# A change to a kernel

A Trainium2 kernel in raw Bass. Each change is traced through the code before it is run; then its result is given, and at the end why.

## The inputs

From the reference program:

~~~python
D_MODEL = 1024
BATCH = 1
SEQ = 256
DEPTH = 2
MEM_LEN = 256
A_HEADS = 4
A_HEAD_DIM = 64
A_WIDTH = A_HEADS * A_HEAD_DIM
CHUNK = 128
MLA_HEADS = 8
MLA_NOPE = 64
MLA_ROPE = 32
MLA_V = 64
Q_LORA = 256
KV_LORA = 128
MLA_WIDTH = MLA_HEADS * MLA_V
Q_BLOCK = 128
ROPE_BASE = 10000.0
C_WIDTH = 256
CONV_W = 3
D_WIDTH = 256
POOL_WINDOWS = (2, 4, 8, 16)
D_GROUP = D_WIDTH // len(POOL_WINDOWS)
MIX_WIDTH = A_WIDTH + MLA_WIDTH + C_WIDTH + D_WIDTH
P_A = 2 * A_WIDTH
P_B = Q_LORA + KV_LORA + MLA_ROPE
P_C = 3 * C_WIDTH
P_D = D_WIDTH
P_IN = P_A + P_B + P_C + P_D
X_HEADS = 4
X_HEAD_DIM = D_MODEL // X_HEADS
N_EXPERTS = 16
N_GROUPS = 4
EXPERTS_PER_GROUP = N_EXPERTS // N_GROUPS
TOP_K = 2
D_FF_EXPERT = 256
ALPHA = (2 * DEPTH) ** 0.25
BETA = (8 * DEPTH) ** -0.25
EPS = 1e-6
kernel_name = "hybrid_headgroup_deepnorm_moe_trunk"
~~~

The reference program's inputs, by name, type and shape:

~~~text
x: float32 [1, 256, 1024]
mem: float32 [1, 256, 1024]
positions: int32 [1, 256]
w_in: float32 [2, 1024, 1952]
gmlp_v_norm_g: float32 [2, 256]
gmlp_w_s: float32 [2, 4, 128, 128]
gmlp_b_s: float32 [2, 4, 128]
mla_q_norm_g: float32 [2, 256]
mla_w_uq: float32 [2, 256, 768]
mla_kv_norm_g: float32 [2, 128]
mla_w_ukv: float32 [2, 128, 1024]
conv_w: float32 [2, 3, 256]
pool_w: float32 [2, 4, 64, 64]
pool_scale: float32 [2, 256]
w_out: float32 [2, 1280, 1024]
ln1_g: float32 [2, 1024]
ln1_b: float32 [2, 1024]
xattn_wq: float32 [2, 1024, 1024]
xattn_wk: float32 [2, 1024, 1024]
xattn_wv: float32 [2, 1024, 1024]
xattn_wo: float32 [2, 1024, 1024]
ln2_g: float32 [2, 1024]
ln2_b: float32 [2, 1024]
router_w: float32 [1024, 16]
router_b: float32 [16]
moe_w_gate: float32 [2, 16, 1024, 256]
moe_w_up: float32 [2, 16, 1024, 256]
moe_w_down: float32 [2, 16, 256, 1024]
ln3_g: float32 [2, 1024]
ln3_b: float32 [2, 1024]
~~~

## The kernel

This version passes the check below. Parts that the changes do not touch are left out, as marked.

~~~python
from contextlib import ExitStack
import numpy as np
import concourse.bass as bass
from concourse import mybir
F32 = mybir.dt.float32
F32R = mybir.dt.float32r
BF16 = mybir.dt.bfloat16
I32 = mybir.dt.int32
ALU = mybir.AluOpType
ACT = mybir.ActivationFunctionType
AX_X = mybir.AxisListType.X
P = 128
CHUNK = 128
A_HEADS, A_DIM = 4, 64
MLA_HEADS, NOPE, ROPE, MLA_V = 8, 64, 32, 64
ROPE_BASE = 10000.0
POOL_WINDOWS = (2, 4, 8, 16)
PAD = max(POOL_WINDOWS)
CONV_W = 3
X_HEADS = 4
N_GROUPS, PER_GROUP = 4, 4
EPS = 1e-6
MLA_SCALE = float(NOPE + ROPE) ** -0.5
GELU_CUBIC = 0.044715
GELU_SCALE = float(np.sqrt(2.0 / np.pi))
MASKED = -1e30
TWO_PI = 2.0 * np.pi
TURN_HI = float(np.float32(6.28125))
TURN_MID = float(np.float32(np.round((TWO_PI - 6.28125) * 2.0**21) / 2.0**21))
TURN_LO = float(np.float32(TWO_PI - TURN_HI - TURN_MID))
ROUND_MAGIC = 1.5 * 2.0**23
PI_BELOW = 3.1415925
RAW_SLOTS = 6
SPLIT_SLOTS = 2
IN_UNITS = ["cq", "ckv", "v", "u", "b", "c", "h", "d"]
U_K = len(IN_UNITS)
K_EARLY = 3
U_OUT = U_K + K_EARLY
OUT_CHUNKS = [(6, 2), (0, 2), (8, 2), (2, 2), (4, 1), (5, 1)]
U_K_LATE = U_OUT + len(OUT_CHUNKS)
K_UNITS = [U_K, U_K + 1, U_K + 2, U_K_LATE]
U_V = U_K_LATE + 1
U_Q = U_V + 4
U_O = U_Q + 4
U_MOE = U_O + 4
def ring_jobs():
    jobs = [(f"xa{i}", "dve") for i in range(4)]
    jobs += [("cq", "act"), ("ckv", "dve"), ("v", "act"), ("ssq", "dve"), ("ssk", "dve"), ("u", "act"),
             ("rb0", "dve"), ("b", "act")]
    jobs += [("qn0", "act"), ("qn1", "act"), ("qr", "dve"), ("qrs", "dve"), ("kn0", "act"), ("kn1", "act"),
             ("vv0", "act"), ("vv1", "act")]
    jobs += [("s0", "act"), ("s1", "act"), ("c", "act"), ("s2", "act"), ("s3", "act"), ("wst", "act"), ("h", "act"),
             ("pt0", "act"), ("pt1", "act"), ("s4", "act"), ("s5", "act"), ("d", "act")]
    jobs += [(f"mt{i}", "dve") for i in range(4)]
    jobs += [("pv0", "dve"), ("xk0", "act"), ("mix", "dve"), ("pt2", "act"), ("pt3", "act"), ("s6", "act"),
             ("s7", "act"), ("xk1", "act"), ("pv1", "dve"), ("pt4", "act"), ("pt5", "act"), ("xk2", "act"),
             ("yd", "dve"), ("pv2", "dve"), ("pt6", "act"), ("pt7", "act"), ("pv3", "dve"), ("xk3", "act")]
    jobs += [(f"xb{i}", "dve") for i in range(4)]
    jobs += [(f"xq{i}", "act") for i in range(4)]
    jobs += [(f"cs{i}", "act") for i in range(4)]
    jobs += [("cpt0", "act")]
    for i in range(4):
        jobs += ([(f"cpt{i + 1}", "act")] if i < 3 else []) + [(f"cpv{i}", "act")]
    jobs += [(f"xc{i}", "dve") for i in range(4)]
    jobs += [("rt0", "act"), ("rt1", "act")]
    jobs += [(f"gb{i}", "act") for i in range(8)]
    return jobs
def hybrid_trunk_kernel(nc, x, mem, positions, w_in, gmlp_v_norm_g, gmlp_w_s, gmlp_b_s, mla_q_norm_g,
                        mla_w_uq, mla_kv_norm_g, mla_w_ukv, conv_w, pool_w, pool_scale, w_out, ln1_g,
                        ln1_b, xattn_wq, xattn_wk, xattn_wv, xattn_wo, ln2_g, ln2_b, router_w, router_b,
                        moe_w_gate, moe_w_up, moe_w_down, ln3_g, ln3_b, rope_freq, rope_sign, pool_inv, pair_order, out):
    _, SEQ, D = x.shape
    DEPTH = w_in.shape[0]
    E = router_w.shape[1]
    T = SEQ // P
    DC = D // P
    MIX = w_out.shape[1]
    YC = MIX // P
    FF = moe_w_gate.shape[3]
    QL = mla_w_uq.shape[1]
    ALPHA = float((2 * DEPTH) ** 0.25)
    assert T == 2 and DC == 8 and YC == 10 and FF == 256 and E == 16 and QL == 256
    UNITS = U_MOE + 3 * E
    JOBS = ring_jobs()
    MISC = len(JOBS)
    while MISC % 4:
        raise AssertionError(f"{MISC} ring jobs: the banks must come round with the layer")
    INDEX = {name: i for i, (name, _) in enumerate(JOBS)}
    unit_jobs = set(IN_UNITS) | {f"xk{i}" for i in range(4)} | {f"xq{i}" for i in range(4)}
    ACT_LAYER = sum(by == "act" for _, by in JOBS)
    DVE_LAYER = sum(by == "dve" for _, by in JOBS) + 2 * E
    MISC_LAYER = sum(n not in unit_jobs for n, _ in JOBS)
    PRO = 1
    def emptied(name, l):
        i = INDEX[name]
        by = JOBS[i][1]
        n = sum(b == by for _, b in JOBS[:i + 1])
        return (l * ACT_LAYER + n) if by == "act" else (l * DVE_LAYER + n + PRO)
    def misc_done(name, l):
        return l * MISC_LAYER + sum(n not in unit_jobs for n, _ in JOBS[:INDEX[name] + 1]) + PRO
    def used(u, l):
        return l * UNITS + (u + 1 + SPLIT_SLOTS)
    def split(u, l):
        return l * UNITS + (u + 1 + RAW_SLOTS)
    with ExitStack() as ctx:
        def sb(name, shape, dt=F32):
            return ctx.enter_context(nc.sbuf_tensor(name, shape, dt))
        def sem(name):
            return ctx.enter_context(nc.semaphore(name))
# ... lines 110 to 112 left out
        X = sb("X", [P, T, D])
# ... lines 114 to 152 left out
        before = sb("before", [P, P])
# ... lines 154 to 157 left out
        ARENA = -(-nc.sbuf_base // 32) * 32
        arena = sb("arena", [P, 11632])
        def rounded(name, off, *shape):
            return nc.alloc_sbuf_tensor_at(name, [P, *shape], F32R, offset=ARENA + 4 * off)
        def at(off, *shape):
            n = int(np.prod(shape))
            v = arena[:, off:off + n]
            if len(shape) == 2:
                v = v.rearrange("p (a b) -> p a b", a=shape[0])
            return v
# ... lines 168 to 212 left out
        ring = ctx.enter_context(nc.psum_tensor("ring", [P, 4, 512], F32))
        quad = ctx.enter_context(nc.psum_tensor("quad", [P, 4, 512], F32))
        def bank(name):
            return ring[:, INDEX[name] % 4, :]
        def to_slot(t):
            return (y_hi, y_lo)[t][:, 8:10, :].rearrange("p a b -> p (a b)")
        def gather_bank(pair, r):
            return ring[:, r % (2 if pair else 4), :]
        def bank2(name):
            return bank(name).rearrange("p (a b) -> p a b", a=2)
        raw_full = [sem(f"raw_full{i}") for i in range(RAW_SLOTS)]
        hi_done = sem("hi_done")
        split_done = sem("split_done")
        unit_used = sem("unit_used")
        misc_ready = sem("misc_ready")
        act_emptied = sem("act_emptied")
        dve_emptied = sem("dve_emptied")
        quad_free = sem("quad_free")
        quad_v = sem("quad_v")
        ident_ready = sem("ident_ready")
        sp_passed = sem("sp_passed")
        pe_passed = sem("pe_passed")
        act_passed = sem("act_passed")
        xhi_done = sem("xhi_done")
        start_full = sem("start_full")
        pre_full = sem("pre_full")
        rw_full = sem("rw_full")
        const_full = sem("const_full")
        small_full = sem("small_full")
        ln_full = sem("ln_full")
        ln_read = sem("ln_read")
        ln_var = sem("ln_var")
        ln_rstd = sem("ln_rstd")
        x_ready = sem("x_ready")
        ws_masked = sem("ws_masked")
        sq_ready = sem("sq_ready")
        wuq_ready = sem("wuq_ready")
        ms_ready = sem("ms_ready")
        rs_ready = sem("rs_ready")
        cn_ready = sem("cn_ready")
        vms_ready = sem("vms_ready")
        vrs_ready = sem("vrs_ready")
        gelu_arg = sem("gelu_arg")
        gelu_tanh = sem("gelu_tanh")
        v_ready = sem("v_ready")
        rope_ready = sem("rope_ready")
        max_ready = sem("max_ready")
        probs_ready = sem("probs_ready")
        pooled = sem("pooled")
        y_ready = sem("y_ready")
        mem_full = sem("mem_full")
        quad_ready = sem("quad_ready")
        xmax_ready = sem("xmax_ready")
        xprobs_ready = sem("xprobs_ready")
        gates_ready = sem("gates_ready")
        xn_hi_done = sem("xn_hi_done")
        xn_lo_done = sem("xn_lo_done")
        member_ready = sem("member_ready")
# ... lines 271 to 292 left out
        STEPS = (E - 2) // 2
        def gate_unit(k):
            return U_MOE + (2 * k if k < 2 else 3 * k - 2)
        def up_unit(k):
            return U_MOE + (1 if k == 0 else 3 * k)
        def down_unit(k):
            return U_MOE + 3 * k + 5 if k < E - 2 else UNITS - E + k
        def slot(u):
            return u % SPLIT_SLOTS if u < U_MOE else (u - U_MOE + 2) % 3
        def slot_before(u):
            return u - (SPLIT_SLOTS if u < U_MOE else 3)
        def unit_slot(u, part, n):
            k = slot(u)
            return (w_third[part][:, 0:n] if k == 2 else (w_hi, w_lo)[part][:, k, 0:n])
        KV_COLS = 192
        KV_PIECES = ((slice(0, 160), slice(0, 160)), (slice(160, 176), slice(144, 160)), (slice(176, 192), slice(128, 144)))
        def kv_views(dst):
            return (dst[:, 1 % SPLIT_SLOTS, 0:DC * KV_COLS].rearrange("p (k n) -> p k n", k=DC),
                    raw[:, 1 % RAW_SLOTS, 0:DC * 160].rearrange("p (k n) -> p k n", k=DC))
        @block.sync
        def _(sp):
            def load(u, l, src, shape, i=0):
                sp.wait_ge(split_done, split(u, l) - RAW_SLOTS + i)
                sp.sem_inc(sp_passed, 1)
                n = int(np.prod(shape))
                dst = raw[:, u % RAW_SLOTS, 0:n].rearrange("p (a b) -> p a b", a=shape[0])
                sp.dma_start(dst, src).then_inc(raw_full[u % RAW_SLOTS], 16)
            def by_columns(w, c0, n):
                return w[:, c0:c0 + n].rearrange("(p c) n -> p c n", c=DC)
            def expert(l, e, what, u, i):
                if what == "d":
                    load(u, l, moe_w_down[l, e].rearrange("(c p) n -> p c n", p=P), (2, D), i)
                else:
                    w = moe_w_gate if what == "g" else moe_w_up
                    load(u, l, w[l, e].rearrange("(p c) n -> p c n", c=DC), (DC, FF), i)
# ... lines 328 to 367 left out
        SMALL_LAYER = 16 * 17
# ... lines 369 to 410 left out
                def load_ln(g, b, n):
                    if n:
                        pool.wait_ge(ln_read, 2 * T * n)
                    pool.dma_start(ln_w[:, 0, :], g.partition_broadcast(P)).then_inc(ln_full, 16)
                    pool.dma_start(ln_w[:, 1, :], b.partition_broadcast(P)).then_inc(ln_full, 16)
                def ln_power(n):
                    for t in range(T):
                        pool.wait_ge(ln_var, n * T + t + 1)
                        nc.gpsimd.tensor_tensor(lr[:, t:t + 1], lv[:, t:t + 1], minus_half[:, 0:1],
                                                ALU.pow).then_inc(ln_rstd, 1)
# ... lines 421 to 441 left out
        DVE_AHEAD = DVE_LAYER - 2 * E + PRO
        @block.scalar
        def _(act):
            def hi(u, l, n, i=0):
                turns = l * (UNITS // RAW_SLOTS * 16) + (u // RAW_SLOTS + 1) * 16
                if not isinstance(i, int):
                    turns = turns + i * 16
                act.wait_ge(raw_full[u % RAW_SLOTS], turns)
                act.wait_ge(unit_used, used(slot_before(u), l) + (i * 6 if not isinstance(i, int) else 0))
                for a in range(2):
                    s = slice(a * n // 2, (a + 1) * n // 2)
                    nc.scalar.copy(unit_slot(u, 0, n)[:, s], raw[:, u % RAW_SLOTS, s]).then_inc(hi_done, 1)
            def hi_rotary(l):
                act.wait_ge(raw_full[1], l * (UNITS // RAW_SLOTS * 16) + 16)
                act.wait_ge(unit_used, used(1 - SPLIT_SLOTS, l))
                h, r = kv_views(w_hi)
                for d, sl in KV_PIECES:
                    nc.scalar.copy(h[:, :, d], r[:, :, sl])
                act.drain().then_inc(hi_done, 1)
                act.drain().then_inc(hi_done, 1)
            def move(name, l, dst, src, scale=1.0, unit=None):
                if unit is None:
                    act.wait_ge(misc_ready, misc_done(name, l))
                else:
                    act.wait_ge(unit_used, used(unit, l))
                nc.scalar.activation(dst, src, ACT.Copy, scale=scale).then_inc(act_emptied, 1)
            def x_high(name, l):
                for j in range(4):
                    act.wait_ge(misc_ready, misc_done(f"{name}{j}", l))
                    t, c = j // 2, 4 * (j % 2)
                    nc.scalar.copy(x_hi[:, c:c + 4, t * P:(t + 1) * P],
                                   bank(f"{name}{j}").rearrange("p (a b) -> p a b", a=4)).then_inc(xhi_done, 1)
            def exps(h, l):
                act.wait_ge(max_ready, l * MLA_HEADS + (h + 1))
                if h >= 4:
                    act.wait_ge(misc_ready, misc_done(f"pt{h - 4}", l))
                p = bank(f"s{h}")
                nc.scalar.activation(probs[:, h % 4, 0:128], p[:, 0:128], ACT.Exp, bias=smax[:, h, 0:1],
                                     accum_out=ssum[:, h, 0:1])
                nc.scalar.activation(probs[:, h % 4, 128:384], p[:, 128:384], ACT.Exp, bias=smax[:, h, 1:2],
                                     accum_out=ssum[:, h, 1:2])
                act.drain().then_inc(act_emptied, 1)
            def probs_t(h, l):
                if h >= 2:
                    act.wait_ge(misc_ready, misc_done(f"pv{h // 2 - 1}", l))
                move(f"pt{h}", l, probsT[:, h % 2, :], bank(f"pt{h}")[:, 0:384])
            def gelu_t(n, l):
                act.wait_ge(gelu_arg, l * 2 + (n + 1))
                nc.scalar.activation(th, gt, ACT.Tanh, scale=GELU_SCALE).then_inc(gelu_tanh, 1)
# ... lines 491 to 498 left out
            NORMAL = 2048
            size = {1: DC * 160, U_OUT + 4: D, U_OUT + 5: D}
            with act.Fori(0, DEPTH) as l:
                def ahead(u):
                    hi(u + SPLIT_SLOTS, l, size.get(u + SPLIT_SLOTS, NORMAL))
# ... lines 504 to 539 left out
                def keys(i):
                    move(f"xk{i}", l, kT[:, 2 * i:2 * i + 2, :], bank2(f"xk{i}"), unit=K_UNITS[i])
                    ahead(K_UNITS[i])
# ... lines 543 to 546 left out
                exps(7, l)
                keys(1)
                probs_t(4, l)
                probs_t(5, l)
                keys(2)
                ahead(U_OUT)
                probs_t(6, l)
                probs_t(7, l)
                for u in range(U_OUT + 1, U_OUT + len(OUT_CHUNKS)):
                    ahead(u)
                keys(3)
                for i in range(3):
                    ahead(U_V + i)
                x_high("xb", l)
                ahead(U_V + 3)
                for t in range(T):
                    for a in range(2):
                        last = nc.scalar.copy(xv[:, t, 512 * a:512 * a + 512], quad[:, 2 * t + a, :])
                last.then_inc(quad_v, 1)
                for i in range(4):
                    move(f"xq{i}", l, qT[:, 2 * i:2 * i + 2, :], bank2(f"xq{i}"), scale=256.0 ** -0.5, unit=U_Q + i)
                    ahead(U_Q + i)
                for h in range(X_HEADS):
                    act.wait_ge(xmax_ready, l * X_HEADS + (h + 1))
                    for t in range(T):
                        nc.scalar.activation(xprobs[:, h, 256 * t:256 * t + 256],
                                             bank(f"cs{h}")[:, 256 * t:256 * t + 256], ACT.Exp,
                                             bias=smax[:, h, t:t + 1], accum_out=ssum[:, h, t:t + 1])
                    act.drain().then_inc(act_emptied, 1)
                def x_probs_t(h):
                    if h >= 2:
                        act.wait_ge(misc_ready, misc_done(f"cpv{h - 2}", l))
                    move(f"cpt{h}", l, xprobsT[:, h % 2, :], bank(f"cpt{h}"))
                x_probs_t(0)
                for h in range(X_HEADS):
                    if h + 1 < X_HEADS:
                        x_probs_t(h + 1)
# ... lines 584 to 592 left out
                nc.scalar.activation(rt[:, 1], bank("rt1")[:, 0:SEQ].rearrange("p (t e) -> p t e", t=T)[:, :, 0:E],
                                     ACT.Exp, scale=-1.0).then_inc(act_emptied, 1)
                for t in range(T):
                    last = nc.scalar.copy(xn_hi[:, t], X[:, t, :].rearrange("p (q c) -> p c q", c=DC))
                last.then_inc(xn_hi_done, 1)
                def tanh(dst, src, g_unit, i=0):
                    act.wait_ge(unit_used, used(g_unit, l) + i)
                    nc.scalar.activation(dst, src, ACT.Tanh, scale=0.5).then_inc(moe_tanh, 1)
                act.wait_ge(fits_ready, l + 1)
                act.sem_inc(act_passed, 1)
                with act.If(act.value_load(fits[0:1, 0:1], min_val=0, max_val=1)):
                    act.sem_inc(act_emptied, 8)
                    def gather_high(pair):
                        for r in range(4):
                            act.wait_ge(gathered, l * 8 + (4 * pair + r + 1))
                            nc.scalar.copy(x_hi[:, 2 * r:2 * r + 2, :],
                                           gather_bank(pair, r).rearrange("p (a b) -> p a b", a=2)).then_inc(gath_hi, 1)
                    def turned_high(k):
                        act.wait_ge(turned, l * E + (k + 1))
                        nc.scalar.copy(y_hi[:, k % 2, :], ring[:, 1, FF:2 * FF]).then_inc(turned_hi, 1)
                    def out_high(g):
                        act.wait_ge(half_out, l * N_GROUPS + (g + 1))
                        for a in range(2):
                            if a:
                                act.wait_ge(unit_used, used(down_unit(PER_GROUP * g + PER_GROUP - 1), l))
                            nc.scalar.copy(y_hi[:, 2 + 2 * a:4 + 2 * a, :],
                                           ring[:, 2 + a, :].rearrange("p (a b) -> p a b", a=2)).then_inc(out_hi, 1)
                    gather_high(0)
                    tanh(s_th[:, 0, :], ring[:, 0, 0:FF], gate_unit(0))
                    act.wait_ge(to_token_done, l + 1)
                    for a in range(2):
                        last = nc.scalar.copy(to_token[:, 2 * a:2 * a + 2, :],
                                              ring[:, 2 + a, :].rearrange("p (a b) -> p a b", a=2))
                    last.then_inc(to_token_moved, 1)
                    for k in range(1, E):
                        if k == E // 2:
# ... lines 629 to 638 left out
                with act.Else():
# ... lines 640 to 643 left out
                    def step(k, i, e):
                        hi(up_unit(k), l, NORMAL, i)
                        act.wait_ge(dve_emptied, l * DVE_LAYER + e * 2 + (DVE_AHEAD + 2 * k - 1))
                        tanh(m_th, ring[:, 2 * (k % 2), :], gate_unit(k), i if isinstance(i, int) else i * 6)
                        hi(up_unit(k) + 1, l, NORMAL, i)
                        hi(up_unit(k) + 2, l, NORMAL, i)
# ... lines 650 to 658 left out
        def _(dve):
            def lo(u, l, n, i=0):
                for a in range(2):
                    c = l * (2 * UNITS) + (2 * u + a + 1)
                    dve.wait_ge(hi_done, c + i * 12 if not isinstance(i, int) else c)
                    s = slice(a * n // 2, (a + 1) * n // 2)
                    last = nc.vector.tensor_tensor(unit_slot(u, 1, n)[:, s], raw[:, u % RAW_SLOTS, s],
                                                   unit_slot(u, 0, n)[:, s].bitcast(F32), ALU.subtract)
                last.then_inc(split_done, 1)
            def lo_rotary(l):
                dve.wait_ge(hi_done, l * (2 * UNITS) + 4)
                w, r = kv_views(w_lo)
                h, _ = kv_views(w_hi)
                for d, sl in KV_PIECES:
                    nc.vector.tensor_tensor(w[:, :, d], r[:, :, sl], h[:, :, d].bitcast(F32), ALU.subtract)
                dve.drain().then_inc(split_done, 1)
            def x_low(name, l, n):
                for j in range(4):
                    dve.wait_ge(xhi_done, l * 16 + (4 * n + j + 1))
                    t, c = j // 2, 4 * (j % 2)
                    s = (slice(None), slice(c, c + 4), slice(t * P, (t + 1) * P))
                    nc.vector.tensor_tensor(x_lo[s], bank(f"{name}{j}").rearrange("p (a b) -> p a b", a=4),
                                            x_hi[s].bitcast(F32), ALU.subtract).then_inc(dve_emptied, 1)
            def split_y(c, n, src):
                nc.vector.tensor_copy(y_hi[:, c:c + n, :], src)
                dve.drain()
                nc.vector.tensor_tensor(y_lo[:, c:c + n, :], src, y_hi[:, c:c + n, :].bitcast(F32),
                                        ALU.subtract).then_inc(y_ready, 1)
                dve.drain()
            def gelu_poly(z):
                nc.vector.tensor_tensor(gt, z, z, ALU.mult)
                dve.drain()
                nc.vector.tensor_scalar(gt, gt, GELU_CUBIC, 1.0, ALU.mult, ALU.add)
                dve.drain()
                nc.vector.tensor_tensor(gt, gt, z, ALU.mult).then_inc(gelu_arg, 1)
            def gelu_end(z, n, l):
                dve.wait_ge(gelu_tanh, l * 2 + (n + 1))
                nc.vector.scalar_tensor_tensor(z, th, 1.0, z, ALU.add, ALU.mult)
                dve.drain()
            def head_max(h, l):
                dve.wait_ge(misc_ready, misc_done(f"s{h}", l))
                p = bank(f"s{h}")
                b = p[:, 0:384]
                diag = bass.AP(b.tensor, b.offset, [list(b.ap[0]), [256, 2], [1, 128]])
                mask = bass.AP(causal[:].tensor, 0, [list(causal[:].ap[0]), [0, 2], [1, 128]])
                nc.vector.tensor_tensor(diag, diag, mask, ALU.add)
                dve.drain()
                nc.vector.tensor_reduce(smax[:, h, 0:1], p[:, 0:128], AX_X, ALU.max, negate=True)
                nc.vector.tensor_reduce(smax[:, h, 1:2], p[:, 128:384], AX_X, ALU.max, negate=True)
                dve.drain().then_inc(max_ready, 1)
            def head_norm(h, l):
                dve.wait_ge(act_emptied, emptied(f"s{h}", l))
                nc.vector.reciprocal(srec[:, h, :], ssum[:, h, :])
                dve.drain()
                nc.vector.tensor_scalar(probs[:, h % 4, 0:128], probs[:, h % 4, 0:128], srec[:, h, 0:1], None, ALU.mult)
                nc.vector.tensor_scalar(probs[:, h % 4, 128:384], probs[:, h % 4, 128:384], srec[:, h, 1:2], None,
                                        ALU.mult)
                dve.drain().then_inc(probs_ready, 1)
            def layer_norm(n, l, done, count, meanwhile=(None, None)):
                def add(t):
                    for a in range(2):
                        s = slice(512 * a, 512 * a + 512)
                        nc.vector.scalar_tensor_tensor(X[:, t, s], X[:, t, s], ALPHA, quad[:, 2 * t + a, :],
                                                       ALU.mult, ALU.add)
                    dve.drain().then_inc(quad_free, 1)
                def stats(t):
                    for a in range(2):
                        nc.vector.bn_stats(bn[:, t, a, :], X[:, t, 512 * a:512 * a + 512])
                    dve.drain()
                    nc.vector.bn_aggr(mv[:, t, :], bn[:, t].rearrange("p a b -> p (a b)"))
                    dve.drain()
                    nc.vector.tensor_scalar(lv[:, t:t + 1], mv[:, t, 1:2], EPS, None,
                                            ALU.add).then_inc(ln_var, 1)
                def affine(t):
                    dve.wait_ge(ln_rstd, l * (3 * T) + (n * T + t + 1))
                    nc.vector.scalar_tensor_tensor(X[:, t, :], X[:, t, :], mv[:, t, 0:1], ln_w[:, 0, :],
                                                   ALU.subtract, ALU.mult).then_inc(ln_read, 1)
                    dve.drain()
                    nc.vector.scalar_tensor_tensor(X[:, t, :], X[:, t, :], lr[:, t:t + 1], ln_w[:, 1, :],
                                                   ALU.mult, ALU.add).then_inc(ln_read, 1)
                    dve.drain().then_inc(x_ready, 1)
# ... lines 740 to 782 left out
            NORMAL = 2048
            size = {1: DC * 160, U_OUT + 4: D, U_OUT + 5: D}
            with dve.Fori(0, DEPTH) as l:
                def split_pair(i):
                    dve.wait_ge(misc_ready, misc_done(f"pv{i}", l))
                    src = bank(f"pv{i}")[:, 0:SEQ]
                    nc.vector.tensor_copy(y_hi[:, 2 + i, :], src)
                    dve.drain()
                    nc.vector.tensor_tensor(y_lo[:, 2 + i, :], src, y_hi[:, 2 + i, :].bitcast(F32), ALU.subtract)
                    dve.drain().then_inc(dve_emptied, 1)
                    dve.drain().then_inc(y_ready, 1)
                def ahead(u):
                    lo(u + SPLIT_SLOTS, l, size.get(u + SPLIT_SLOTS, NORMAL))
# ... lines 796 to 901 left out
                W = PAD + SEQ
# ... lines 903 to 984 left out
                def view(v, dims):
                    return bass.AP(v.tensor, v.offset, [list(v.ap[0])] + dims)
                def ranks(v, r, n):
                    N = PER_GROUP
# ... lines 989 to 1036 left out
                with dve.If(dve.value_load(fits[0:1, 0:1], min_val=0, max_val=1)):
                    def gather_low(pair):
                        for r in range(4):
                            dve.wait_ge(gath_hi, l * 8 + (4 * pair + r + 1))
                            nc.vector.tensor_tensor(x_lo[:, 2 * r:2 * r + 2, :],
                                                    gather_bank(pair, r).rearrange("p (a b) -> p a b", a=2),
                                                    x_hi[:, 2 * r:2 * r + 2, :].bitcast(F32),
                                                    ALU.subtract).then_inc(gath_lo, 1)
                    def gated(k):
                        dve.wait_ge(moe_tanh, l * E + (k + 1))
                        nc.vector.scalar_tensor_tensor(s_t[:, k % 2, :], s_th[:, k % 2, :], 1.0, ring[:, 0, 0:FF],
                                                       ALU.add, ALU.mult).then_inc(dve_emptied, 1)
                    def times_up(k):
                        dve.drain()
                        dve.wait_ge(unit_used, used(up_unit(k), l))
                        nc.vector.scalar_tensor_tensor(s_t[:, k % 2, :], s_t[:, k % 2, :], slot_gates[:, k:k + 1],
                                                       ring[:, 1, 0:FF], ALU.mult, ALU.mult).then_inc(dve_emptied, 1)
                    def turned_low(k):
                        dve.wait_ge(turned_hi, l * E + (k + 1))
                        nc.vector.tensor_tensor(y_lo[:, k % 2, :], ring[:, 1, FF:2 * FF], y_hi[:, k % 2, :].bitcast(F32),
                                                ALU.subtract).then_inc(h_ready, 1)
                    def out_low(g):
                        for a in range(2):
                            dve.wait_ge(out_hi, l * 2 * N_GROUPS + (2 * g + a + 1))
                            last = nc.vector.tensor_tensor(y_lo[:, 2 + 2 * a:4 + 2 * a, :],
                                                           ring[:, 2 + a, :].rearrange("p (a b) -> p a b", a=2),
                                                           y_hi[:, 2 + 2 * a:4 + 2 * a, :].bitcast(F32), ALU.subtract)
                        last.then_inc(out_split, 1)
                    gather_low(0)
                    dve.wait_ge(slot_gated, l + 1)
# ... lines 1067 to 1083 left out
                with dve.Else():
                    def hidden(par, gates_of, u, i, e):
                        t = m_t[:, par, :]
                        dve.wait_ge(moe_tanh, l * E + (e + 1))
                        nc.vector.scalar_tensor_tensor(t, m_th, 1.0, ring[:, 2 * par, :], ALU.add,
                                                       ALU.mult).then_inc(dve_emptied, 1)
                        dve.drain()
                        dve.wait_ge(unit_used, used(u, l) + i)
                        nc.vector.tensor_tensor(t, t, ring[:, 2 * par + 1, :], ALU.mult).then_inc(dve_emptied, 1)
                        dve.drain()
                        t2 = t.rearrange("p (a b) -> p a b", a=2)
# ... lines 1095 to 1102 left out
                    def gate_rows(e):
                        a = gbc[:, 0, :]
                        return bass.AP(a.tensor, a.offset + e * SEQ, [list(a.ap[0]), [0, 2], [1, SEQ]])
                    def lo_step(k, i):
                        for u in range(up_unit(k), up_unit(k) + 3):
                            lo(u, l, NORMAL, i)
                    dve.wait_ge(act_emptied, emptied("gb7", l))
                    hidden(0, gate_rows(0), up_unit(0), 0, 0)
                    lo_step(1, 0)
                    hidden(1, gate_rows(1), up_unit(1), 0, 1)
                    lo_step(2, 0)
                    hidden(0, gate_rows(2), up_unit(2), 0, 2)
                    lo_step(3, 0)
                    with dve.Fori(1, STEPS) as i:
                        hidden(1, gate_rows(i * 2 + 1), up_unit(3) - 6, i * 6, i * 2 + 1)
                        lo_step(2, i)
                        hidden(0, gate_rows(i * 2 + 2), up_unit(2), i * 6, i * 2 + 2)
                        lo_step(3, i)
                    hidden(1, gate_rows(E - 1), up_unit(E - 1), 0, E - 1)
                    dve.sem_inc(gath_lo, 8)
                    dve.sem_inc(out_split, N_GROUPS)
                layer_norm(2, l, moe_done, l + 1)
        @block.tensor
        def _(pe):
            mm = nc.tensor.matmul
            def free(name, l):
                i = INDEX[name]
                if i >= 4:
                    before = JOBS[i - 4][0]
                    pe.wait_ge(act_emptied if JOBS[i - 4][1] == "act" else dve_emptied, emptied(before, l))
                else:
                    pe.wait_ge(dve_emptied, l * DVE_LAYER + PRO)
                return bank(name)
            def three(out, a_hi, a_lo, b_hi, b_lo, first, last):
                mm(out, a_hi, b_hi, start=first, stop=False)
                mm(out, a_hi, b_lo, start=False, stop=False)
                return mm(out, a_lo, b_hi, start=False, stop=last)
            def unit_views(u, k, n):
                return (unit_slot(u, 0, k * n).rearrange("p (k n) -> p k n", k=k),
                        unit_slot(u, 1, k * n).rearrange("p (k n) -> p k n", k=k))
            def rows_out(out, u, cols, l, n=256):
                h, lw = unit_views(u, DC, n)
                for k in range(DC):
                    r = three(out, cols(h[:, k, :]), cols(lw[:, k, :]), x_hi[:, k, :], x_lo[:, k, :], k == 0, k == DC - 1)
                return r
            def project(name, u, l, wait=True):
                pe.wait_ge(split_done, split(u, l))
                o = free(name, l)
                for c in range(2):
                    r = rows_out(o[:, c * SEQ:(c + 1) * SEQ], u, lambda v: v[:, c * P:(c + 1) * P], l)
                r.then_inc(unit_used, 1)
            def into_quad(a_hi, a_lo, c0, n, u, l, first, last, i=0, values=False):
                pe.wait_ge(split_done, split(u, l) + i)
                h, lw = unit_views(u, n, D)
                for t in range(T):
                    s = slice(t * P, (t + 1) * P)
                    for k in range(n):
                        for a in range(2):
                            r = three(quad[:, 2 * t + a, :], a_hi[:, c0 + k, s], a_lo[:, c0 + k, s],
                                      h[:, k, 512 * a:512 * a + 512], lw[:, k, 512 * a:512 * a + 512],
                                      first and k == 0, last and k == n - 1)
                    if last and t == 0 and not values:
                        r.then_inc(quad_ready, 1)
                r.then_inc(unit_used, 1)
            def transpose_x(name, l, n):
                for j in range(4):
                    t, c0 = j // 2, 4 * (j % 2)
                    if name == "mt":
                        pe.wait_ge(mem_full, l * 16 + 16)
                    else:
                        pe.wait_ge(x_ready, l * (3 * T) + (n * T + t + 1))
                    o = free(f"{name}{j}", l)
                    for c in range(4):
                        src = (mem_in if name == "mt" else X)[:, t, :].rearrange("p (q c) -> p c q", c=DC)[:, c0 + c, :]
                        r = nc.tensor.transpose(o[:, c * P:(c + 1) * P], src, ident[:])
                    r.then_inc(misc_ready, 1)
# ... lines 1179 to 1181 left out
            def scores(h, l):
                o = free(f"s{h}", l)
                n0, r0 = 64 * (h % 2), 32 * (h % 4)
                for t in range(T):
                    q, k = slice(t * P, (t + 1) * P), slice(0, (t + 1) * P)
                    d = o[:, 0:128] if t == 0 else o[:, 128:384]
                    mm(d, qn[n0:n0 + 64, h // 2, q], kn[n0:n0 + 64, h // 2, k], start=True, stop=False)
                    r = mm(d, qr[r0:r0 + 32, h // 4, q], kr[r0:r0 + 32, k], start=False, stop=True)
                r.then_inc(misc_ready, 1)
            def probs_t(h, l):
                pe.wait_ge(probs_ready, l * MLA_HEADS + (h + 1))
                o = free(f"pt{h}", l)
                for j, c in enumerate((0, 128, 256)):
                    r = nc.tensor.transpose(o[:, c:c + 128], probs[:, h % 4, c:c + 128], ident[:])
                r.then_inc(misc_ready, 1)
            def attend(i, l):
                o = free(f"pv{i}", l)
                pe.wait_ge(act_emptied, emptied(f"pt{2 * i + 1}", l))
                for h in (2 * i, 2 * i + 1):
                    rows = slice(64 * (h % 2), 64 * (h % 2) + 64)
                    mm(o[rows, 0:256], vv[:, 0, 64 * h:64 * h + 64], probsT[:, h % 2, 0:256], start=True, stop=False,
                       skip_group_check=True)
                    r = mm(o[rows, 128:256], vv[:, 1, 64 * h:64 * h + 64], probsT[:, h % 2, 256:384], start=False,
                           stop=True, skip_group_check=True)
                r.then_inc(misc_ready, 1)
            with pe.Fori(0, DEPTH) as l:
                transpose_x("xa", l, 0)
                pe.wait_ge(dve_emptied, emptied("xa3", l))
                project("cq", 0, l)
                pe.wait_ge(split_done, split(1, l))
# ... lines 1212 to 1237 left out
                project("b", 4, l)
                pe.wait_ge(dve_emptied, emptied("rb0", l))
                pe.wait_ge(small_full, l * SMALL_LAYER + SMALL_LAYER)
                def cols(v, off, dims):
                    return bass.AP(v.tensor, v.offset + off, [list(v.ap[0])] + dims)
# ... lines 1243 to 1250 left out
                HK = NOPE + MLA_V
# ... lines 1252 to 1258 left out
                for t in range(T):
                    o = free(f"vv{t}", l)
                    mm(o, cn[:, 2, t * P:(t + 1) * P], cols(wukv[:], NOPE, [[HK, 8], [1, MLA_V]]), start=True,
                       stop=True).then_inc(misc_ready, 1)
                pe.wait_ge(act_emptied, emptied("vv1", l))
                pe.wait_ge(rope_ready, l + 1)
                scores(0, l)
# ... lines 1266 to 1281 left out
                attend(0, l)
                pe.wait_ge(dve_emptied, emptied("mt3", l))
                project("xk0", K_UNITS[0], l)
                pe.wait_ge(v_ready, l + 1)
                pe.wait_ge(act_emptied, emptied("wst", l))
                o = free("mix", l)
                for h in range(A_HEADS):
# ... lines 1289 to 1310 left out
                def out_unit(i, need):
                    c0, n = OUT_CHUNKS[i]
                    pe.wait_ge(y_ready, l * 11 + need)
                    into_quad(y_hi, y_lo, c0, n, U_OUT + i, l, i == 0, i == len(OUT_CHUNKS) - 1)
                out_unit(0, 1)
                attend(2, l)
                probs_t(6, l)
                probs_t(7, l)
                out_unit(1, 3)
                attend(3, l)
                out_unit(2, 5)
                out_unit(3, 5)
                out_unit(4, 6)
                out_unit(5, 7)
                project("xk3", K_UNITS[3], l)
                pe.wait_ge(quad_free, l * (3 * T) + T)
                for i in range(4):
                    into_quad(x_hi, x_lo, 2 * i, 2, U_V + i, l, i == 0, i == 3, values=True)
                transpose_x("xb", l, 1)
                pe.wait_ge(dve_emptied, emptied("xb3", l))
                for i in range(4):
                    project(f"xq{i}", U_Q + i, l)
                pe.wait_ge(quad_v, l + 1)
                for h in range(X_HEADS):
                    o = free(f"cs{h}", l)
                    pe.wait_ge(act_emptied, emptied(f"xq{h}", l))
                    for t in range(T):
                        for c in range(2):
                            r = mm(o[:, t * 256:(t + 1) * 256], qT[:, 2 * h + c, t * P:(t + 1) * P], kT[:, 2 * h + c, :],
                                   start=c == 0, stop=c == 1)
                    r.then_inc(misc_ready, 1)
                def x_probs_t(h):
                    pe.wait_ge(xprobs_ready, l * X_HEADS + (h + 1))
                    o = free(f"cpt{h}", l)
                    for m in range(2):
                        for t in range(T):
                            c = 256 * m + 128 * t
                            r = nc.tensor.transpose(o[:, c:c + P], xprobs[:, h, 256 * t + 128 * m:256 * t + 128 * m + P],
                                                    ident[:])
                    r.then_inc(misc_ready, 1)
                x_probs_t(0)
                for h in range(X_HEADS):
                    if h + 1 < X_HEADS:
                        x_probs_t(h + 1)
                    o = free(f"cpv{h}", l)
                    pe.wait_ge(act_emptied, emptied(f"cpt{h}", l))
                    for c in range(2):
                        for m in range(2):
# ... lines 1359 to 1364 left out
                transpose_x("xc", l, 2)
                pe.wait_ge(dve_emptied, emptied("xc3", l))
                o = free("rt0", l)
                for k in range(DC):
# ... lines 1369 to 1371 left out
                o = free("rt1", l)
                pe.wait_ge(act_emptied, emptied("rt0", l))
                for t in range(T):
                    r = nc.tensor.transpose(o[:, t * P:(t + 1) * P], logitsT[:, t * P:(t + 1) * P], ident[:])
# ... lines 1376 to 1383 left out
                mm(counts[:, 8:12], every, member[0], start=True, stop=False)
                mm(counts[:, 8:12], every, member[1], start=False, stop=True).then_inc(placed, 1)
                pe.wait_ge(fits_ready, l + 1)
                pe.sem_inc(pe_passed, 1)
                with pe.If(pe.value_load(fits[0:1, 0:1], min_val=0, max_val=1)):
                    pe.sem_inc(misc_ready, 8)
                    def gather(pair):
                        for r in range(4):
                            if r < 2 and pair:
                                pe.wait_ge(dve_emptied, l * DVE_LAYER + (DVE_AHEAD + E - 1 + r))
                            elif pair:
                                pe.wait_ge(gath_lo, l * 8 + (4 * pair + r - 1))
                            for c in range(2):
                                o = gather_bank(pair, r)[:, c * 2 * P:(c + 1) * 2 * P]
                                for t in range(T):
                                    sl = (y_hi, y_lo)[t][:, 8 + pair, :]
                                    mm(o, xn_hi[:, t, 2 * r + c, :], sl, start=t == 0, stop=False)
                                    last = mm(o, xn_lo[:, t, 2 * r + c, :], sl, start=False, stop=t == T - 1)
                            last.then_inc(gathered, 1)
                    def project_slots(b, u, g):
                        pe.wait_ge(split_done, split(u, l))
                        h, lw = unit_views(u, DC, FF)
                        s = slice(P * (g % 2), P * (g % 2) + P)
                        for c in range(DC):
                            r = three(ring[:, b, 0:FF], x_hi[:, c, s], x_lo[:, c, s], h[:, c, :], lw[:, c, :],
                                      c == 0, c == DC - 1)
                        r.then_inc(unit_used, 1)
                    def turn(k):
                        pe.wait_ge(dve_emptied, l * DVE_LAYER + (DVE_AHEAD + 2 * (k + 1)))
                        for c in range(2):
                            r = nc.tensor.transpose(ring[:, 1, FF + c * P:FF + (c + 1) * P],
                                                    s_t[:, k % 2, c * P:(c + 1) * P], ident[:])
                        r.then_inc(turned, 1)
                    def down(k):
                        pe.wait_ge(split_done, split(down_unit(k), l))
                        pe.wait_ge(h_ready, l * E + (k + 1))
                        if k % PER_GROUP == 0 and k:
                            pe.wait_ge(out_split, l * N_GROUPS + k // PER_GROUP)
                        h, lw = unit_views(down_unit(k), 2, D)
                        for a in range(2):
                            for c in range(2):
                                s = slice(c * P, (c + 1) * P)
                                r = three(ring[:, 2 + a, :], y_hi[:, k % 2, s], y_lo[:, k % 2, s],
                                          h[:, c, 512 * a:512 * a + 512], lw[:, c, 512 * a:512 * a + 512],
                                          k % PER_GROUP == 0 and c == 0, k % PER_GROUP == PER_GROUP - 1 and c == 1)
                            if k % PER_GROUP == PER_GROUP - 1 and a == 0:
                                r.then_inc(half_out, 1)
                        r.then_inc(unit_used, 1)
                    def scatter(g):
                        pe.wait_ge(out_split, l * N_GROUPS + (g + 1))
                        for t in range(T):
                            for a in range(2):
                                for i, y in enumerate((y_hi, y_lo)):
                                    r = mm(quad[:, 2 * t + a, :], to_token[:, g, t * P:(t + 1) * P],
                                           y[:, 2 + 2 * a:4 + 2 * a, :].rearrange("p a b -> p (a b)"),
                                           start=g == 0 and i == 0, stop=g == N_GROUPS - 1 and i == 1)
                            if g == N_GROUPS - 1 and t == 0:
                                r.then_inc(quad_ready, 1) if a == 1 else None
                        return r
                    def to_token_turns():
                        for g in range(N_GROUPS):
                            for t in range(T):
                                c = (g % 2) * SEQ + t * P
                                r = nc.tensor.transpose(ring[:, 2 + g // 2, c:c + P],
                                                        to_slot(t)[:, g * P:(g + 1) * P].bitcast(F32), ident[:])
                        r.then_inc(to_token_done, 1)
                    pe.wait_ge(slots_ready, l * 2 + 1)
                    pe.wait_ge(xn_lo_done, l + 1)
                    gather(0)
                    pe.wait_ge(gates_ready, l + 1)
                    pe.wait_ge(slots_ready, l * 2 + 2)
                    pe.wait_ge(quad_free, l * (3 * T) + 2 * T)
                    for g in range(N_GROUPS):
                        for t in range(T):
                            r = mm(quad[:, 0, 4 * g:4 * g + 4], to_slot(t)[:, g * P:(g + 1) * P].bitcast(F32),
                                   gates[:, t, 4 * g:4 * g + 4], start=t == 0, stop=t == T - 1)
                    r.then_inc(slot_gated, 1)
                    pe.wait_ge(gath_lo, l * 8 + 4)
                    for k in range(E):
# ... lines 1463 to 1465 left out
                        elif k:
                            pe.wait_ge(dve_emptied, l * DVE_LAYER + (DVE_AHEAD + 2 * k - 1))
                        project_slots(0, gate_unit(k), k // PER_GROUP)
                        if k:
# ... lines 1470 to 1483 left out
                    down(E - 1)
                    scatter(N_GROUPS - 1).then_inc(moe_done, 1)
                with pe.Else():
                    pe.wait_ge(gates_ready, l + 1)
# ... lines 1488 to 1495 left out
                    def moe_in(b, u, i):
                        pe.wait_ge(split_done, split(u, l) + i)
                        for c in range(2):
                            r = rows_out(ring[:, b, c * SEQ:(c + 1) * SEQ], u, lambda v: v[:, c * P:(c + 1) * P], l)
                        r.then_inc(unit_used, 1)
                    def moe_down(par, u, i, e, first=False, last=False):
                        pe.wait_ge(h_ready, l * E + (e + 1))
                        into_quad(y_hi, y_lo, 2 * par, 2, u, l, first, last, i)
                    pe.wait_ge(act_emptied, emptied("gb7", l))
                    for k in range(2):
                        moe_in(2 * k, gate_unit(k), 0)
                        moe_in(2 * k + 1, up_unit(k), 0)
                    pe.wait_ge(quad_free, l * (3 * T) + 2 * T)
                    def step(k, i, e, first=False):
                        pe.wait_ge(dve_emptied, l * DVE_LAYER + e * 2 + (DVE_AHEAD + 2 * k - 2))
                        moe_in(2 * (k % 2), gate_unit(k), i)
                        moe_down(k % 2, down_unit(k - 2), i, e + (k - 2), first=first)
                        moe_in(2 * (k % 2) + 1, up_unit(k), i)
# ... lines 1514 to 1526 left out
_INS = ['x', 'mem', 'positions', 'w_in', 'gmlp_v_norm_g', 'gmlp_w_s', 'gmlp_b_s', 'mla_q_norm_g', 'mla_w_uq',
# ... lines 1528 to 1544 left out
def kernel(**inputs):
# ... lines 1546 to 1550 left out
    for name, a in {**given, **shape_constants()}.items():
        arrays[f"in_{name}"] = a
        args.append(nc.dram_tensor(f"in_{name}", a.shape, mybir.dt.from_np(a.dtype), kind="ExternalInput").ap())
    shape = inputs["x"].shape
    args.append(nc.dram_tensor("out_x", list(shape), F32, kind="ExternalOutput").ap())
# ... lines 1556 to 1559 left out
~~~

## The check

Each version is built for the chip and then run in the instruction-level simulator with its race detector on. The run must end, and the outputs must be finite and agree with the reference within bounds. A version can fail by a data race, a semaphore race, a deadlock, NaN or inf, wrong values, a read of memory that it has not written, or a refusal by the build. The simulator fills memory that was never written with NaN and refuses most reads of bytes that still belong to an earlier tile.

## Change 1, to the kernel above

~~~diff
--- before.py
+++ after.py
@@ -82,9 +82,7 @@
     assert T == 2 and DC == 8 and YC == 10 and FF == 256 and E == 16 and QL == 256
     UNITS = U_MOE + 3 * E
     JOBS = ring_jobs()
-    MISC = len(JOBS)
-    while MISC % 4:
-        raise AssertionError(f"{MISC} ring jobs: the banks must come round with the layer")
+    assert len(JOBS) % 4 == 0, "the banks must come round with the layer"
     INDEX = {name: i for i, (name, _) in enumerate(JOBS)}
     unit_jobs = set(IN_UNITS) | {f"xk{i}" for i in range(4)} | {f"xq{i}" for i in range(4)}
     ACT_LAYER = sum(by == "act" for _, by in JOBS)
@@ -228,7 +226,7 @@
         act_emptied = sem("act_emptied")
         dve_emptied = sem("dve_emptied")
         quad_free = sem("quad_free")
-        quad_v = sem("quad_v")
+        values_moved = sem("values_moved")
         ident_ready = sem("ident_ready")
         sp_passed = sem("sp_passed")
         pe_passed = sem("pe_passed")
@@ -562,7 +560,7 @@
                 for t in range(T):
                     for a in range(2):
                         last = nc.scalar.copy(xv[:, t, 512 * a:512 * a + 512], quad[:, 2 * t + a, :])
-                last.then_inc(quad_v, 1)
+                last.then_inc(values_moved, 1)
                 for i in range(4):
                     move(f"xq{i}", l, qT[:, 2 * i:2 * i + 2, :], bank2(f"xq{i}"), scale=256.0 ** -0.5, unit=U_Q + i)
                     ahead(U_Q + i)
@@ -1128,8 +1126,8 @@
             def free(name, l):
                 i = INDEX[name]
                 if i >= 4:
-                    before = JOBS[i - 4][0]
-                    pe.wait_ge(act_emptied if JOBS[i - 4][1] == "act" else dve_emptied, emptied(before, l))
+                    last, by = JOBS[i - 4]
+                    pe.wait_ge(act_emptied if by == "act" else dve_emptied, emptied(last, l))
                 else:
                     pe.wait_ge(dve_emptied, l * DVE_LAYER + PRO)
                 return bank(name)
@@ -1145,7 +1143,7 @@
                 for k in range(DC):
                     r = three(out, cols(h[:, k, :]), cols(lw[:, k, :]), x_hi[:, k, :], x_lo[:, k, :], k == 0, k == DC - 1)
                 return r
-            def project(name, u, l, wait=True):
+            def project(name, u, l):
                 pe.wait_ge(split_done, split(u, l))
                 o = free(name, l)
                 for c in range(2):
@@ -1330,7 +1328,7 @@
                 pe.wait_ge(dve_emptied, emptied("xb3", l))
                 for i in range(4):
                     project(f"xq{i}", U_Q + i, l)
-                pe.wait_ge(quad_v, l + 1)
+                pe.wait_ge(values_moved, l + 1)
                 for h in range(X_HEADS):
                     o = free(f"cs{h}", l)
                     pe.wait_ge(act_emptied, emptied(f"xq{h}", l))
@@ -1437,8 +1435,8 @@
                                     r = mm(quad[:, 2 * t + a, :], to_token[:, g, t * P:(t + 1) * P],
                                            y[:, 2 + 2 * a:4 + 2 * a, :].rearrange("p a b -> p (a b)"),
                                            start=g == 0 and i == 0, stop=g == N_GROUPS - 1 and i == 1)
-                            if g == N_GROUPS - 1 and t == 0:
-                                r.then_inc(quad_ready, 1) if a == 1 else None
+                        if g == N_GROUPS - 1 and t == 0:
+                            r.then_inc(quad_ready, 1)
                         return r
                     def to_token_turns():
                         for g in range(N_GROUPS):
~~~

### Trace

1. The diff, hunk by hunk.
 - Head of the kernel: the `MISC` name and its `while MISC % 4: raise` become `assert len(JOBS) % 4 == 0`. Host code only.
 - Semaphore `quad_v` becomes `values_moved` at the allocation, in the same place in the list.
 - ScalarE: `last.then_inc(quad_v, 1)` becomes `last.then_inc(values_moved, 1)`, after the copies of the four `quad` banks to `xv`.
 - TensorE `free`: `before = JOBS[i - 4][0]` becomes `last, by = JOBS[i - 4]`. Semaphores `act_emptied` and `dve_emptied`.
 - TensorE `project`: the parameter `wait=True` goes.
 - TensorE: `pe.wait_ge(quad_v, l + 1)` becomes `pe.wait_ge(values_moved, l + 1)`.
 - TensorE `scatter`: the `quad_ready` increment leaves the loop over `a` and stands after it, inside the loop over `t`. Semaphore `quad_ready`, `quad` banks 0 to 3.

2. The job count. Is `len(JOBS)` a multiple of 4, so that the assert holds? By the lists: xa 4; then cq, ckv, v, ssq, ssk, u, rb0, b: 8, total 12; qn0 to vv1: 8, total 20; s0 to d: s0, s1, c, s2, s3, wst, h, pt0, pt1, s4, s5, d: 12, total 32; mt 4, total 36; pv0, xk0, mix, pt2, pt3, s6: 6, total 42; s7, xk1, pv1, pt4, pt5, xk2: 6, total 48; yd, pv2, pt6, pt7, pv3, xk3: 6, total 54; xb 4, 58; xq 4, 62; cs 4, 66; cpt0, 67; the loop gives 2+2+2+1 = 7, total 74; xc 4, 78; rt 2, 80; gb 8, 88. 88 % 4 is 0, and the assert holds, as the old loop's condition was false.
 Does anything else read `MISC`? The printed uses are `MISC_LAYER` and `misc_done`, which are separate names computed from `JOBS`. No printed line takes `MISC` alone. Left-out lines could, but nothing printed suggests one.

3. The renamed semaphore. Who raises `values_moved`, and who waits? The allocation is `values_moved = sem("values_moved")`. ScalarE raises it once a layer after the copies; TensorE waits for `l + 1`. Layer 0 takes it 0 to 1 against a wait of 1; layer 1 takes it to 2 against a wait of 2.
 Is the name already taken by a tensor or a semaphore? The printed semaphores hold no `values_moved`; `vms_ready`, `v_ready`, `to_token_moved` differ. The old wait and increment are both in the diff, and no printed line still names `quad_v`. The allocation count stays the same.
 The increment sits on the last copy only. It is the same instruction as before the change, so completion is signalled at the same point of ScalarE's strict FIFO queue.

4. `free`. Does unpacking give the same wait? `JOBS` holds pairs (name, engine). For `free("cq", l)`, i = 4, `JOBS[0]` is ("xa0", "dve"): last = "xa0", by = "dve", so the wait is on `dve_emptied` at `emptied("xa0", l)` = l * DVE_LAYER + 1 + 1. Old: the same. For a middle name, "pv0" has i = 36, `JOBS[32]` is ("mt0", "dve"): `dve_emptied` again. For the last, "gb7", i = 87, `JOBS[83]` is ("gb3", "act"): `act_emptied`. Each agrees with the old expression.
 Could the new local `last` shadow something that the function uses? `free` has parameters `name, l` and locals `i, last, by`; `last` is bound only in the branch that uses it, and `return bank(name)` needs neither. Python makes it local to `free`, so the `last` of `gather` or the parameter `last` of `three` and `into_quad` is untouched. The old local `before` shadowed the tensor `before` only inside `free`; removing that changes nothing, since `free` does not read the tensor.

5. `project`. Does any caller pass `wait`? Printed calls are `project("cq", 0, l)`, `project("b", 4, l)`, `project("xk0", K_UNITS[0], l)`, `project("xk3", K_UNITS[3], l)` and `project(f"xq{i}", U_Q + i, l)`, three arguments each. The body never read `wait` in the printed lines: `pe.wait_ge(split_done, split(u, l))` runs unconditionally. A left-out call with `wait=` would raise TypeError; its argument would have been without effect, and no printed call has the form.

6. `scatter`. Does `quad_ready` rise the same number of times, on the same instruction? Run g = 3 (the last; N_GROUPS is 4). Old: t = 0, a = 0: two matmuls into bank 0, the if is entered, the conditional yields None. a = 1: two matmuls into bank 1, r is the second (y_lo), `then_inc(quad_ready, 1)`. New: after the loop over a ends at t = 0, r is the matmul for a = 1, i = 1, into bank 1; one increment. The same instruction and the same count.
 The indentation matters: the new `if` stands at the depth of `for a in range(2):`, so it is inside `for t in range(T):`. For t = 1 the condition is false. For g = 0 to 2 it is false. The total is 1 for each layer, as before.
 Does the increment collide with one already on r? For t = 0 the r is followed by the t = 1 matmuls; the caller's `scatter(N_GROUPS - 1).then_inc(moe_done, 1)` lands on the t = 1, a = 1, i = 1 matmul into bank 3. Two different instructions, so `moe_done` and `quad_ready` do not share one.
 Is the signal early for banks 0 and 1? Both banks of t = 0 are fully accumulated at that instruction: `stop` is true on i = 1 at g = 3 for each. The Trainium skill's page on TensorE states that MATMULs start and complete in program order, so the increment from bank 1's last matmul covers bank 0 too. The reader's waits in `layer_norm` are partly left out, but the signal it meets is unchanged.

7. The Else path and `into_quad`. `into_quad` raises `quad_ready` at `last and t == 0 and not values`, which is not in the diff. Both branches still give one count per layer norm, so the values the waits expect stay level between the branches.

8. Weighing. Every hunk resolves to the same instructions, waits and counts: 88 jobs satisfy the assert, the renamed semaphore is complete among its printed uses, `free` waits alike, the dropped parameter is unread. The riskiest place is the moved `quad_ready` increment; `if g == N_GROUPS - 1 and t == 0:` after the loop over `a` puts it on the a = 1, i = 1 matmul, as before. The remaining doubt is a left-out use of a removed name. The forecast is a pass.

Verdict before the run: it passes the check (chance of passing: 97 in 100).

### Result

The version deadlocked.

~~~text
DeadlockException: Deadlock detected!
simulate(): machine quiescent with 10 timeline(s) still parked — deadlock:
  Core 0: PE waits for DVE, DVE waits for PE.
  The program has branches, so an instruction said to be still to come may never run.
  Core 0: PE is stuck at I-7639 (FusedRegOps, just before kernel.py:1175): x_ready (Sem128) is 6 and must be >= 7. DVE I-2291 (Drain, just before kernel.py:724) adds 1 on each pass of its loop, and DVE is stuck in that loop at I-3456; 5 more instructions would add to it.
  Core 0: DVE is stuck at I-3456 (TensorScalarPtr, kernel.py:719): quad_ready (Sem146) is 2 and must be >= 3. PE I-4566 (Matmult, kernel.py:1137) adds 1 on each pass of its loop, and PE is stuck in that loop at I-7639; 2 more instructions would add to it.
  Core 0: SP is stuck at I-127 (EventSemaphore, just before kernel.py:317): split_done (Sem107) is 84 and must be >= 85. DVE I-1741 (TensorTensor, kernel.py:663) adds 1 on each pass of its loop, and DVE is stuck in that loop at I-3456; 92 more instructions would add to it.
  Core 0: PL is stuck at I-536 (TensorTensor, kernel.py:417): ln_var (Sem126) is 4 and must be >= 5. DVE 
~~~

## Trying a fix

The message has DVE at kernel.py:719, the addition in `layer_norm`, with `quad_ready` at 2 and 3 needed: the third norm of layer 0. PE already waits in layer 1 for `x_ready` 7, the first of the values which that norm would raise from 6. In `scatter`, the changed `if g == N_GROUPS - 1 and t == 0:` has the indentation of `for t in range(T):`, not of `for a in range(2):` as before. It therefore runs after both passes, when `t` is 1, and never increments. Step 6 misread that depth. SP's `split_done` 84 and PL's `ln_var` 4 appear to be followers; the message is cut at PL. A repair can put one increment on bank 1's last matmul, inside the `t` loop. Indenting both lines keeps the simplification. The Else path's `into_quad` tests `t` within its loop.

~~~diff
--- before.py
+++ after.py
@@ -1436,6 +1436,6 @@
                                            y[:, 2 + 2 * a:4 + 2 * a, :].rearrange("p a b -> p (a b)"),
                                            start=g == 0 and i == 0, stop=g == N_GROUPS - 1 and i == 1)
-                        if g == N_GROUPS - 1 and t == 0:
-                            r.then_inc(quad_ready, 1)
+                            if g == N_GROUPS - 1 and t == 0:
+                                r.then_inc(quad_ready, 1)
                         return r
                     def to_token_turns():
~~~

For group 3 the test now runs once after each pass over `a`. At `t` 0 it marks bank 1's final matmul, so `quad_ready` reaches 3 and DVE can finish the norm that PE awaits. At `t` 1 it does nothing, and `moe_done` stays on bank 3's last matmul. Instruction and count equal those of the passing version. The other hunks only rename or drop unread names, so little risk of a hidden second fault remains. Chance of passing: 98 in 100.

The patched version passed the check.

The run confirms that the increment inside the loop over `t` removes the deadlock, with right values in the simulator; the patched version was not run on a chip. The patch cures the fault, keeps the simplification without the test on `a`, and adds no order. The forecast's "only rename or drop unread names" is too narrow: the job-count hunk also replaces the `while` and its `raise` by an `assert`.

## Why change 1 failed

The rule comes from the code: in Python an `if` at the depth of `for t in range(T):` runs once that loop has ended, when `t` is T - 1, so a test on `t == 0` there is false for every `g`. Before the change the `if` stood one level deeper and ran once for each `t`. A chip would hang as well: the Trainium skill's page on hangs names an unsatisfiable set of semaphore waits as a cause. Not run on a chip.

The trace in hindsight. Step 6 went wrong. It claims the new `if` "is inside `for t in range(T):`", because it stands at the depth of `for a in range(2):`. In the diff `if g == N_GROUPS - 1 and t == 0:` is level with `return r`, four columns left of `for a in range(2):`. The nesting was asserted and not compared with those two lines.

The old code is also misread in steps 1 and 6. There the `if` already followed the loop over `a`, so `a` was always 1 and `if a == 1 else None` was redundant; the edit really took the line out of the loop over `t`. Step 6's one increment for the new code, its "The total is 1 for each layer, as before" and its "the signal it meets is unchanged" are false as a result. Step 7's claim that both branches still give one count is false too, and so are the "as before" of step 8 and its "Every hunk resolves to the same instructions, waits and counts". Steps 2 to 5 hold for the printed lines: the job count, the rename, `free` and `project`.

To carry over. When a change moves a semaphore increment out of a nested loop, compare its column with each enclosing `for` and the `return`, and count the increments using the loop variables' values after the loop; a test on `t == 0` placed after the loop never fires when T is 2.
